# A change to a kernel

A Trainium2 kernel in Tile. Each change is traced through the code before it is run; then its result is given, and at the end why.

## The inputs

From the reference program:

~~~python
D_MODEL = 2048
BATCH = 1
SEQ = 128
DEPTH = 1
DEC_BATCH = 1
DEC_SEQ = 256
PAST_LEN = 128
GRID_W = 64
HEAD_DIM = 128
N_HEADS_A = 8
W_A = N_HEADS_A * HEAD_DIM
GROUP_DIM = 128
N_GROUPS_F = 4
W_F = N_GROUPS_F * GROUP_DIM
N_GROUPS_C = 4
W_C = N_GROUPS_C * GROUP_DIM
CHUNK = 128
MAX_WIN_R = 8
WIN_C = 16
QBLK = 128
D_FF = 4 * D_MODEL
N_MOD = 6
IN_WIDTH = 3 * W_A + W_F + 2 * W_C + 3 * D_MODEL
RMS_EPS = 1e-6
kernel_name = "hybrid_natten_fnet_gmlp_diffusion_step"
_first_inputs = setup_inputs
_narrow_inputs = setup_inputs
~~~

The reference program's inputs, by name, type and shape:

~~~text
x_prompt: float32 [1, 128, 2048]
x_sample: float32 [1, 256, 2048]
cache_k: float32 [1, 1, 128, 8, 128]
cache_v: float32 [1, 1, 128, 8, 128]
c: float32 [1, 2048]
c_ctx: float32 [2048]
w_ada: float32 [1, 2048, 12288]
b_ada: float32 [1, 12288]
g_pre_mix: float32 [1, 2048]
g_post_mix: float32 [1, 2048]
g_pre_mlp: float32 [1, 2048]
g_post_mlp: float32 [1, 2048]
w_in: float32 [1, 2048, 10752]
rpb: float32 [1, 8, 15, 31]
g_sgu: float32 [1, 4, 128]
w_spatial: float32 [1, 4, 128, 128]
b_spatial: float32 [1, 4, 128]
w_br_a: float32 [1, 1024, 2048]
w_br_f: float32 [1, 512, 2048]
w_br_c: float32 [1, 512, 2048]
w_out: float32 [1, 2048, 2048]
w_mlp1: float32 [1, 2048, 8192]
w_mlp2: float32 [1, 8192, 2048]
~~~

## The kernel

This version passes the check below. Parts that the changes do not touch are left out, as marked.

~~~python
import math
from collections import deque
from contextlib import ExitStack
import numpy as np
import concourse.bass as bass
import concourse.tile as tile
from concourse import mybir
from concourse._compat import with_exitstack
from concourse.masks import make_identity
F32 = mybir.dt.float32
F32R = mybir.dt.float32r
AF = mybir.ActivationFunctionType
ALU = mybir.AluOpType
AX = mybir.AxisListType
P = 128
D = 2048
KT = D // P
TOK = 384
NT = 3
SEG = ((0, 0, 128), (1, 128, 384))
EPS = 1e-6
# ... lines 22 to 25 left out
OFF_Q, OFF_K, OFF_V, OFF_F, OFF_U, OFF_VG = 0, 1024, 2048, 3072, 3584, 4096
OFF_G = (4608, 4608 + 2048, 4608 + 4096)
@with_exitstack
def hybrid_layer_kernel(ctx: ExitStack, tc: tile.TileContext, I: dict, O: dict):
    nc = tc.nc
    PS = bass.MemoryType.PSUM
    cst = ctx.enter_context(tc.tile_pool(name="cst", bufs=1))
    area = ctx.enter_context(tc.tile_pool(name="area", bufs=1))
    wp = ctx.enter_context(tc.tile_pool(name="wp", bufs=3))
    tp = ctx.enter_context(tc.tile_pool(name="tp", bufs=2))
    pacc = ctx.enter_context(tc.tile_pool(name="pacc", bufs=6, space=PS))
    pmis = ctx.enter_context(tc.tile_pool(name="pmis", bufs=2, space=PS))
    dram = ctx.enter_context(tc.tile_pool(name="dram", bufs=1, space=bass.MemoryType.DRAM))
# ... lines 39 to 41 left out
    w_out = I["w_out"][0]
# ... lines 43 to 46 left out
    def acc_tile(name):
        return pacc.tile([P, 512], F32, tag="acc", name=name)
    def mis_tile(name):
        return pmis.tile([P, 512], F32, tag="mis", name=name)
    def tt(eng, out, a, b, op):
        eng.tensor_tensor(out=out, in0=a, in1=b, op=op)
    def f32(ap):
        return ap.bitcast(F32)
    def split(full, hi, lo):
        nc.scalar.copy(out=hi, in_=full)
        tt(nc.vector, lo, full, f32(hi), ALU.subtract)
    R_BUFS = 4
    H_BUFS = 4
    RED_AFTER = 4
    ADD_AFTER = 9
    N_EARLY = 6
    stream = []
    state = {"done": 0, "dma": 0}
    halves = deque()
    raws = {}
    late = deque()
    urgent = deque()
    side = deque()
    delayed = []
# ... lines 71 to 73 left out
    def emit_dma(i):
        _, w, k0, nk, c0, nc_ = stream[i][:6]
        if i < early["n"]:
            raw = early_raw[i % N_EARLY]
        else:
            raw = wp.tile([P, 1024], F32, tag="raw", name=f"raw{i}", bufs=R_BUFS)
# ... lines 80 to 84 left out
    def advance():
# ... lines 86 to 95 left out
        raw = raws.pop(i)
        if e[0] == "W":
            for hf in range(e[3] * e[5] // 512):
                hi = wp.tile([P, 512], F32R, tag="whi", name=f"whi{i}_{hf}", bufs=H_BUFS)
                lo = wp.tile([P, 512], F32R, tag="wlo", name=f"wlo{i}_{hf}", bufs=H_BUFS)
# ... lines 101 to 104 left out
    def next_half():
        while not halves:
            advance()
        h = halves.popleft()
        while len(halves) < H_BUFS - 2 and state["done"] < len(stream):
            advance()
        return h
    def slot():
        for _ in range(1 if len(late) <= 6 else 2 if len(late) <= 12 else 3):
# ... lines 114 to 124 left out
    def flush():
        while late:
            late.popleft()()
    def WA(w, nkt, c0):
        return [("W", w, k, 4, c0, 256) for k in range(0, nkt, 4)]
    def WB(w, k0, nkt, c0):
        return [("W", w, k, 2, c0, 512) for k in range(k0, k0 + nkt, 2)]
    ident = cst.tile([P, P], F32, name="ident")
    make_identity(nc, ident)
    ones = cst.tile([P, P], F32, name="ones")
    nc.vector.memset(ones, 1.0)
    mhalf = cst.tile([P, 16], F32, name="mhalf")
    nc.vector.memset(mhalf, -0.5)
    bT = cst.tile([P, 6, 16], F32, name="bT")
    cT = cst.tile([P, 32], F32, name="cT")
    vT = cst.tile([P, 52], F32, name="vT")
    silT = cst.tile([P, 2, 16], F32, name="silT")
# ... lines 142 to 149 stand in the diff
    g_pre_mlp = vT[:, 32:48]
    g_sgu = vT[:, 48:52]
    def bc2(v16):
        return v16.unsqueeze(1).to_broadcast([P, 2, v16.shape[1]])
    def rsqrt_mean(out, ssq, n, count):
        nc.vector.tensor_scalar(out=out, in0=ssq, scalar1=1.0 / count, scalar2=EPS,
                                op0=ALU.mult, op1=ALU.add)
        nc.gpsimd.tensor_tensor(out=out, in0=out, in1=mhalf[:, :n], op=ALU.pow)
    def rsqrt_add(out, ssq, part, n, count):
        nc.vector.scalar_tensor_tensor(out=out, in0=ssq, scalar=1.0 / count, in1=part, op0=ALU.mult, op1=ALU.add)
        nc.gpsimd.tensor_tensor(out=out, in0=out, in1=mhalf[:, :n], op=ALU.pow)
    def diag(dst, r):
        tt(nc.vector, dst, ident.unsqueeze(1).to_broadcast([P, NT, P]), r.unsqueeze(2).to_broadcast([P, NT, P]), ALU.mult)
    def nop():
        pass
    hA = area.tile([P, 2, 16, TOK], F32R, tag="A", name="hA")
    bx = area.tile([P, 16 * 386], F32, tag="B1", name="bx")
    er = [area.tile([P, 8 * 386], F32, tag=f"B2{c}", name=f"er{c}") for c in "ab"]
    S1 = area.tile([P, 4, 1536], F32, tag="S1", name="S1a")
    xT = area.tile([P, 16, TOK], F32, tag="S2", name="xT")
# ... lines 170 to 176 stand in the diff
    vb = tp.tile([P, P], F32, tag="sq", name="vbias")
    nc.sync.dma_start(out=vc[0:16, :], in_=row16(I["c_ctx"]))
    nc.scalar.dma_start(out=vc[16:32, :], in_=row16(I["c"][0]))
    nc.sync.dma_start(out=x_nat[:, 0, :], in_=I["x_prompt"][0])
    for t in range(2):
        nc.sync.dma_start(out=x_nat[:, 1 + t, :], in_=I["x_sample"][0, t * P:(t + 1) * P])
    nc.scalar.dma_start(out=vg_[0:16, :], in_=row16(I["g_pre_mix"][0]))
    nc.scalar.dma_start(out=vg_[16:32, :], in_=row16(I["g_post_mix"][0]))
    nc.scalar.dma_start(out=vg_[32:48, :], in_=row16(I["g_pre_mlp"][0]))
    nc.scalar.dma_start(out=vg_[48:52, :], in_=I["g_sgu"][0])
    nc.scalar.dma_start(out=vb[0:96, :], in_=row16(I["b_ada"][0]))
    pv = mis_tile("pv")
    nc.tensor.transpose(pv[:, 0:32], vc[0:32, :], ident[0:32, 0:32])
    nc.vector.tensor_copy(out=cT, in_=pv[:, 0:32])
    nc.scalar.activation(out=silT.rearrange("p v k -> p (v k)"), in_=cT, func=AF.Sigmoid)
    tt(nc.vector, silT.rearrange("p v k -> p (v k)"), silT.rearrange("p v k -> p (v k)"), cT, ALU.mult)
    mods = {}
    CHUNKS = [(1, 0, 4), (1, 4, 4), (1, 8, 4), (1, 12, 4), (0, 0, 4), (0, 4, 4), (0, 8, 4), (0, 12, 4)]
    def new_mod(i):
        if i < len(CHUNKS):
            mods[i] = mis_tile(f"sc{i}")
            nc.vector.memset(mods[i], 0.0)
    new_mod(0)
    def ada_pe(i, kk0):
        m, c0, nk = CHUNKS[i]
        wd = nk * P
        nr = 8 // nk
        def run(raw):
            ps = mods[i]
            for q in range(nr):
                k = kk0 + q
                r = raw[:, q * wd:(q + 1) * wd]
                g = 32 * (k % 4)
                nc.tensor.matmul(ps[g:g + 2, :wd], silT[:, :, k], r, start=k < 4, stop=k >= KT - 4)
            if kk0 + nr == KT:
                mod_ready(i)
# ... lines 213 to 222 stand in the diff
                elif m == 5:
                    if "t" not in a2bc:
                        a2bc["t"] = area.tile([P, 2, D], F32, tag="a2", name="a2")
                    accs[m, j] = [a2bc["t"][:, v, 512 * j:512 * (j + 1)] for v in range(2)]
                else:
                    if "t" not in evacuated:
                        evacuated["t"] = area.tile([P, 2, 2, 512], F32, tag="B2a", name="corr")
                    accs[m, j] = [evacuated["t"][:, int(m == "f"), v, :] for v in range(2)]
            acc = accs[m, j]
            for q in range(2):
                k = kk0 + q
                r = raw[:, q * 512:(q + 1) * 512]
                for v in range(2):
                    if k == 0:
                        nc.vector.tensor_scalar(out=acc[v], in0=r, scalar1=vec[:, v, 0:1],
                                                scalar2=None, op0=ALU.mult)
# ... lines 239 to 244 left out
    def row_sums(two):
        pb = mis_tile("sum")
# ... lines 247 to 249 left out
        row = tp.tile([P, 256], F32, tag="row", name="rowsum", bufs=1)
        nc.scalar.copy(out=row, in_=pb[:, 0:256])
        return row
    def row_out(row, name):
        dr = dram.tile([4, 256], F32, name=name)
        nc.gpsimd.dma_start(out=dr, in_=row.rearrange("(g r) n -> g r n", r=32)[:, 0, :])
        return dr.rearrange("(v h) n -> v (h n)", v=2)
    def row_in(dst, dr):
        for v in range(2):
            nc.gpsimd.dma_start(out=dst[v], in_=dr[v:v + 1, :].to_broadcast([P, 512]))
    def plus1_times(dst, m, g, s):
        nc.vector.scalar_tensor_tensor(out=dst[:, :, s], in0=modT[:, m, :, s], scalar=1.0,
                                       in1=bc2(g[:, s]), op0=ALU.add, op1=ALU.mult)
    def mod_done(m, j):
        s = slice(4 * j, 4 * j + 4)
        def red():
            last["row"] = row_sums(accs.pop((m, j)))
        def tr():
            pr = mis_tile(f"red{m}{j}")
            row = last.pop("row")
            for n in range(2):
                nc.tensor.transpose(pr[:, n * P:(n + 1) * P], row[:, n * P:(n + 1) * P], ident)
            last["red"] = pr
        def fin():
            dst = modT[:, m, :, s]
# ... lines 275 to 284 stand in the diff
        def load():
            for q, src in enumerate((I["b_ada"][0:1, 5 * D + 512 * j:5 * D + 512 * (j + 1)],
                                     I["g_post_mlp"][0:1, c])):
                a2bc[j, q] = tp.tile([P, 512], F32, tag="sq", name=f"bg{j}{q}")
                nc.gpsimd.dma_start(out=a2bc[j, q], in_=src.to_broadcast([P, 512]))
        two = [a2bc["t"][:, v, c] for v in range(2)]
        def red():
            accs.pop((5, j))
            a2bc["row"] = row_out(row_sums(two), f"gt2row{j}")
        def back():
            row_in(two, a2bc.pop("row"))
        def fin():
            for q, op in enumerate((ALU.add, ALU.mult)):
                tt(nc.vector, a2bc["t"][:, :, c], a2bc["t"][:, :, c],
                   a2bc[j, q].unsqueeze(1).to_broadcast([P, 2, 512]), op)
        return [load, red, back] + [nop] * 10 + [fin]
    def ADA(m, j):
        fin = (lambda: gt2_done(j)) if m == 5 else mod_done(m, j)
        return [("D", w_ada, k, 2, m * D + 512 * j, 512, ada_dve(m, j, k, fin, silT)) for k in range(0, KT, 2)]
    def corr_done(name):
        h = {}
        def red():
# ... lines 307 to 310 left out
        def add():
            dst, after = evacuated[name]
# ... lines 313 to 320 left out
    def CORR(name, c0):
        fin = corr_done(name)
        return [("D", w_in, k, 2, c0, 512, ada_dve(name, 0, k, fin, modT[:, 0])) for k in range(0, KT, 2)]
    NJ = 3
    last = {}
# ... lines 326 to 329 left out
    for _, k0, nk in CHUNKS[:CHUNKS.index((0, 0, 4))]:
# ... lines 331 to 334 left out
    for k in range(0, KT, 4):
        for p, c in enumerate(T_COLS):
            e_w.append(("W", w_in, k, 4, c, 256))
            work.extend([("t", p, k), ("t", p, k + 2)])
    SCHED = "ssssssssWH sssWCsssWCssWCh " + "WChshssWCsssWCssWCh " * 3 + "WChshsssWCssssWCh " * 3 + "WCHWCWCC"
    stream.extend((e_ada if ch == "s" else e_w).popleft() for ch in SCHED if ch in "sW")
    assert not e_ada and not e_w
    early["n"] = len(stream)
    main = WA(w_in, KT, OFF_K + 256)
    for c in (0, 256):
        main += WA(w_in, KT, OFF_Q + 512 + c)
    for c in (0, 256):
        main += WA(w_in, KT, OFF_K + 512 + c)
    main += WB(w_in, 0, KT, OFF_V + 512)
    main += WB(w_in, 0, KT, OFF_VG)
    for c in (0, 256):
        main += WA(w_in, KT, OFF_U + c)
    for p in range(8):
        for gi in range(3):
# ... lines 354 to 366 stand in the diff
    for i, e in enumerate(main):
        stream.append(e)
        if i in CORR_AT:
# ... lines 370 to 376 stand in the diff
        def run(raw):
            for q in range(2):
                tag, b0, nb = (("B1", 0, 6), ("B2a", 6, 3), ("B2b", 9, 3))[(k0 + q >= 6) + (k0 + q >= 9)]
                if tag not in last:
                    last[tag] = area.tile([P, 2, nb, 512], F32R, tag=tag, name=f"wz{tag}")
                k = k0 + q - b0
                last["w", k0 + q] = (last[tag][:, 0, k, :], last[tag][:, 1, k, :])
                split(raw[:, q * 512:(q + 1) * 512], *last["w", k0 + q])
        return ("D", w2, 48 + k0, 2, 1536, 512, run)
    mlp = []
    for qd in range(4):
        if qd == 0:
            for k in range(0, KT, 2):
                for p in range(NJ):
                    mlp.append(("W", w1, k, 2, 256 * p, 256))
# ... lines 392 to 404 left out
    dl = []
# ... lines 406 to 414 left out
        def run():
            pt = acc_tile(f"pxt{k}")
            for t in range(NT):
                nc.tensor.transpose(pt[:, t * P:(t + 1) * P], x_nat[:, t, k * P:(k + 1) * P], ident)
            if k % 2:
                nc.scalar.copy(out=xT[:, k, :], in_=pt[:, :TOK])
            else:
                nc.vector.tensor_copy(out=xT[:, k, :], in_=pt[:, :TOK])
        return run
    def sq_x(t):
        def run():
            nc.scalar.activation(out=S1.rearrange("p a n -> p (a n)")[:, t * D:(t + 1) * D], in_=x_nat[:, t, :],
                                 func=AF.Square, accum_out=st[:, t:t + 1])
# ... lines 428 to 433 left out
    def rs_bc2():
        pr0 = acc_tile("pr0")
        nc.tensor.matmul(pr0[:, :TOK], ones, last["dg0"].rearrange("p t n -> p (t n)"), start=True, stop=True)
        last["rbc"] = tp.tile([P, TOK], F32, tag="tb", name="rbc", bufs=1)
# ... lines 438 to 445 left out
    xtask.extend(sq_x(t) for t in range(NT))
    xtask.extend(do_xT(k) for k in range(5))
    xtask.append(rs_bc)
    xtask.extend(do_xT(k) for k in range(5, 10))
    xtask.append(rs_bc2)
    xtask.extend(do_xT(k) for k in range(10, KT))
    def mod_ready(i):
        m, c0, nk = CHUNKS[i]
        row = tp.tile([P, 512], F32, tag="sq", name=f"row{i}")
        nc.scalar.copy(out=row[:, :nk * P], in_=mods.pop(i)[:, :nk * P])
        new_mod(i + 1)
        def fin():
            pr = mis_tile(f"fin{i}")
# ... lines 459 to 477 left out
        for v, lo, hi in SEG:
# ... lines 479 to 484 left out
        nc.scalar.copy(out=hA[:, 0, k, :], in_=htmp[k])
# ... lines 486 to 488 left out
    def make_h(k, nk, shift):
        def a():
# ... lines 491 to 493 left out
            if nk == 2:
# ... lines 495 to 497 left out
        def b():
            h_lo(k + 1, shift)
            h_hi(k + 3, shift)
            h_lo(k + 2, shift)
            h_lo(k + 3, shift)
        return [a, b] if nk == 4 else [a]
    def of(x):
        return lambda p, k: x[:, p, k, :]
    src_h = of(hA)
    def mm3(out, wh, wl, xh, xl, start, stop):
# ... lines 508 to 527 stand in the diff
        xl = src(1, k)[:, t * P:(t + 1) * P]
        nc.tensor.matmul(ps[t], xh, hi, start=first, stop=False)
        nc.tensor.matmul(ps[t], xh, lo, start=False, stop=False)
        nc.tensor.matmul(ps[t], xl, hi, start=False, stop=last_)
# ... lines 532 to 542 stand in the diff
        ps = [acc_tile(f"{name}_{t}") for t in range(NT)]
        for k in range(nkt):
            h = next_half()
            mmB(ps, h, k_off + k, src, k == 0, k == nkt - 1)
            slot()
        late.extend(evac(ps))
    def tokv(u):
        return u.rearrange("p (t n) -> p t n", t=NT)
    def featv(u):
        return u.rearrange("p (n t) -> p n t", t=TOK)
    def evac_tok(dst, after=None):
        def one(ps, t):
            def run():
                nc.scalar.copy(out=dst[:, t, :], in_=ps[t])
                if after is not None and t == NT - 1:
                    after()
            return run
        return lambda ps: [one(ps, t) for t in range(NT)]
    def evac_feat(dst, n0, scale=None):
        def one(ps, n):
            def run():
                if scale is None:
                    nc.vector.tensor_copy(out=dst[:, n0 + n, :], in_=ps[n][:, :TOK])
                else:
                    nc.scalar.activation(out=dst[:, n0 + n, :], in_=ps[n][:, :TOK], func=AF.Copy, scale=scale)
# ... lines 568 to 578 left out
        ps = early_ps[kind, b]
        for kk in range(k, k + (1 if kind == "w" else 2)):
# ... lines 581 to 590 left out
    for ch in SCHED:
        if ch in "sW":
            advance()
            for _ in range(3):
                if xtask:
                    xtask.popleft()()
        elif ch in "Cc":
            consume()
            if ch == "C":
                consume()
        elif ch == "h" and todo:
            todo.popleft()()
        elif ch == "H":
# ... lines 604 to 618 stand in the diff
    S2 = area.tile([P, 4, 1536], F32, tag="S2", name="S2a")
    oA = area.tile([P, 2, 8, TOK], F32R, tag="B1", name="oA")
    oF = {}
    at2 = area.tile([P, 8 * 386], F32, tag="B2b", name="att2")
    v_u = (v0_u, tokv(S2[:, 0]))
    q_u = (q0_u, featv(S2[:, 1]))
    k_u = (k0_u, featv(S2[:, 2]))
    vg_u = tokv(S2[:, 3])
    u_u = featv(S1[:, 0])
    new_k = O["new_k"][0, 0].rearrange("s h d -> s (h d)")
# ... lines 629 to 633 left out
        def run():
            v_ready[g] = True
            nc.gpsimd.dma_start(out=new_v[:, 512 * g:512 * (g + 1)], in_=v_u[g][:, 0, :])
# ... lines 637 to 658 left out
    def do_ck(g):
        def run():
            pc = mis_tile(f"pck{g}")
            for h in range(4):
                nc.tensor.transpose(pc[:, h * P:(h + 1) * P], ckn[:, (4 * g + h) * P:(4 * g + h + 1) * P], ident)
            nc.vector.tensor_copy(out=ckT[:, 4 * g:4 * g + 4, :].rearrange("p h s -> p (h s)"), in_=pc)
# ... lines 665 to 678 left out
        def run():
            a()
            b()
        return run
    def put_o(po, dst, k):
        nc.scalar.copy(out=dst[:, 0, k, 0:TOK], in_=po)
# ... lines 685 to 707 left out
        def run():
            po = mis_tile(f"f3{g}")
            nc.tensor.matmul(po[:, 0:FC], dftc[:, 0, :], ft[:, 0:FC], start=True, stop=True)
            nc.tensor.matmul(po[:, FC:TOK], dftc[:, 1, :], ft[:, FC:TOK], start=True, stop=True)
            heads["f", g] = po
        return run
    def four4(g):
        def run():
            po = heads.pop(("f", g))
            nc.scalar.copy(out=ft[:, FC:TOK], in_=po[:, FC:TOK])
            for t0, n, c0, s0 in ((0, P, 0, FC), (P, 2 * P, 65, FC + 63)):
                h = n // 2
                cc, ss = po[:, c0 + 1:c0 + h], ft[:, s0:s0 + h - 1]
                nc.scalar.copy(out=fo[:, t0:t0 + h + 1:h], in_=po[:, c0:c0 + h + 1:h])
                tt(nc.vector, fo[:, t0 + 1:t0 + h], cc, ss, ALU.add)
                tt(nc.vector, fo[:, t0 + n - 1:t0 + h:-1], cc, ss, ALU.subtract)
            put_o(fo, oF["t"], g)
# ... lines 725 to 742 left out
    def att_max(h):
        def run():
            p0, p1 = heads.pop(h)
            s0 = tp.tile([P, 512], F32, tag="sq", name=f"s0_{h}")
            s1 = tp.tile([P, TOK], F32, tag="ta", name=f"s1_{h}", bufs=1)
# ... lines 748 to 759 left out
    def att_exp(h):
        def run():
            _, _, parts, n = soft[h]
            for i, s in enumerate(parts):
                nc.scalar.activation(out=s, in_=s, func=AF.Exp, bias=n[:, i:i + 1], accum_out=n[:, 4 + i:5 + i])
        return run
    def att_norm(h):
        def run():
            _, _, parts, n = soft[h]
            nc.vector.reciprocal(out=n[:, 8:11], in_=n[:, 4:7])
            for i, s in enumerate(parts):
                nc.vector.tensor_scalar(out=s, in0=s, scalar1=n[:, 8 + i:9 + i], scalar2=None, op0=ALU.mult)
        return run
    def att_t(h):
        def run():
            s0, s1, _, _ = soft.pop(h)
            pa = mis_tile(f"pa{h}")
            pb = mis_tile(f"pb{h}")
            for kt in range(4):
                nc.tensor.transpose(pa[:, kt * P:(kt + 1) * P], s0[:, kt * P:(kt + 1) * P], ident)
            for kt in range(3):
                c1 = (kt + 1) % 3 * P
                nc.tensor.transpose(pb[:, kt * P:(kt + 1) * P], s1[:, c1:c1 + P], ident)
            heads[h] = (pa, pb)
        return run
    def att_p(h):
        def run():
            pa, pb = heads.pop(h)
            nc.vector.tensor_copy(out=pt[:, :, 0:P], in_=pa.rearrange("p (k q) -> p k q", k=4))
            nc.scalar.copy(out=pt[:, 0:3, P:256], in_=pb[:, :TOK].rearrange("p (k q) -> p k q", k=3))
# ... lines 790 to 792 left out
        def run():
            assert v_ready[g]
            po = mis_tile(f"po{h}")
            c = slice(hh * P, (hh + 1) * P)
            nc.tensor.matmul(po[:, 0:P], v_u[g][:, 0, c], pt[:, 3, 0:P], start=True, stop=True)
            nc.tensor.matmul(po[:, P:TOK], v_u[g][:, 1, c], pt[:, 0, :], start=True, stop=False)
            nc.tensor.matmul(po[:, P:TOK], v_u[g][:, 2, c], pt[:, 1, :], start=False, stop=False)
            nc.tensor.matmul(po[:, P:TOK], cv[:, h * P:(h + 1) * P], pt[:, 2, :], start=False, stop=True)
            heads[h] = po
# ... lines 802 to 805 left out
        def run():
            pk = mis_tile(f"pk{g}")
            for hh in range(4):
                nc.tensor.transpose(pk[:, hh * P:(hh + 1) * P], k_u[g][:, hh, 0:P], ident)
            kn = tp.tile([P, 512], F32, tag="sq", name=f"kn{g}")
            nc.scalar.copy(out=kn, in_=pk)
            nc.gpsimd.dma_start(out=new_k[:, 512 * g:512 * (g + 1)], in_=kn)
# ... lines 813 to 834 left out
    def v_ssq(t):
        def run():
            nc.scalar.activation(out=gct, in_=vg_u[:, t, :], func=AF.Square)
            nc.vector.tensor_reduce(out=st[:, 4 * t:4 * t + 4], in_=gct.rearrange("p (g d) -> p g d", g=4),
                                    axis=AX.X, op=ALU.add)
# ... lines 840 to 843 left out
        def run():
            v3 = vg_u[:, t, :].rearrange("p (g d) -> p g d", g=4)
            tt(nc.vector, v3, v3, st[:, 12 + 4 * t:16 + 4 * t].unsqueeze(2).to_broadcast([P, 4, P]), ALU.mult)
        return run
    def gate1(g):
        def run():
            pg = mis_tile(f"pg{g}")
            for t in range(NT):
                nc.tensor.matmul(pg[:, t * P:(t + 1) * P], vg_u[:, t, g * P:(g + 1) * P], wsT[:, g, :],
                                 start=True, stop=True)
            heads["g", g] = pg
# ... lines 855 to 905 left out
    src_m = lambda p, k: mt[p][:, k, :]
    src_o = lambda p, k: oA[:, p, k, :] if k < 8 else oF["t"][:, p, k - 8, :] if k < 12 else gt["o"][:, p, k - 12, :]
    sigs = {}
    SIG = (("ta", 1), ("tb", 1)), (("z", 2), ("z", 2)), (("sq", 2), ("sq", 2))
    def sig_evac(gi):
        def one(ps, n):
            def run():
                tag, bufs = SIG[gi][n]
                s = tp.tile([P, TOK], F32, tag=tag, name=f"sig{gi}{n}", bufs=bufs)
                nc.scalar.activation(out=s, in_=ps[n][:, :TOK], func=AF.Sigmoid)
                sigs[gi, n] = s
            return run
        return lambda ps: [one(ps, n) for n in range(2)]
    def br_evac(p, gi):
        def mul(ps, n):
            def run():
                s = sigs[gi, n]
                tt(nc.vector, s, ps[n][:, :TOK], s, ALU.mult)
                if gi:
                    tt(nc.vector, sigs[0, n], sigs[0, n], s, ALU.add)
            return run
        def hi(n):
            return lambda: nc.scalar.copy(out=mt[0][:, 2 * p + n, :], in_=sigs[0, n])
        def lo(n):
            return lambda: tt(nc.vector, mt[1][:, 2 * p + n, :], sigs[0, n], f32(mt[0][:, 2 * p + n, :]), ALU.subtract)
        def tasks(ps):
            t = [mul(ps, n) for n in range(2)]
            if gi == 2:
                t += [nop, hi(0), both(lo(0), hi(1)), lo(1)]
            return t
        return tasks
    u_ready.append(True)
    for p in range(8):
        for gi in range(3):
            blockA(f"g{gi}_{p}", src_h, KT, sig_evac(gi))
        for gi, (nk, off) in enumerate(((8, 0), (4, 8), (4, 12))):
            assert "att1" in progress
            if p == 0 and gi == 2:
                while side:
                    side.popleft()()
# ... lines 946 to 1073 stand in the diff
            def run():
                dst = accn[:, t, c]
                if qd == 0:
                    nc.scalar.copy(out=dst, in_=ps[t])
                else:
                    tt(nc.vector, dst, ps[t], dst, ALU.add)
                if qd == 3:
                    nc.scalar.activation(out=ps[t], in_=dst, func=AF.Square, accum_out=ssq3[:, t, n:n + 1])
                    if n < 3:
                        tt(nc.vector, dst, dst, a2bc["t"][:, min(t, 1), c], ALU.mult)
# ... lines 1084 to 1127 stand in the diff
    for k in range(2 * NZ, KT):
        last["w", k] = next_half()
    for t in range(NT):
        for k in range(KT):
            mmB1(ps3, last["w", k], k, src_f, t, k == 0, k == KT - 1)
        if t == 0:
            flush()
    outs = (O["y_prompt"][0], O["y_sample"][0, 0:P], O["y_sample"][0, P:2 * P])
    for t in range(NT):
        nc.vector.tensor_reduce(out=st[:, 12 + t:13 + t], in_=ssq3[:, t, 0:3], axis=AX.X, op=ALU.add)
        nc.vector.tensor_scalar(out=st[:, 8 + t:9 + t], in0=st[:, 12 + t:13 + t], scalar1=1.0 / D, scalar2=EPS,
                                op0=ALU.mult, op1=ALU.add)
    for t in range(NT):
        w2_evac(3, 3)(ps3)[t]()
        y3 = tp.tile([P, 512], F32, tag="sq", name=f"y3_{t}")
        tt(nc.vector, y3, accn[:, t, 1536:2048], a2bc["t"][:, min(t, 1), 1536:2048], ALU.mult)
# ... lines 1144 to 1152 stand in the diff
        "g_pre_mlp", "g_post_mlp", "w_in", "rpb", "g_sgu", "w_spatial", "b_spatial", "w_br_a", "w_br_f", "w_br_c",
        "w_out", "w_mlp1", "w_mlp2"]
_OUTS = [("y_prompt", (1, 128, 2048)), ("y_sample", (1, 256, 2048)),
         ("new_k", (1, 1, 128, 8, 128)), ("new_v", (1, 1, 128, 8, 128))]
def _constants():
    def dft(n):
        i = np.arange(n)
        a = 2.0 * np.pi * ((i[:, None] * i[None, :]) % n) / n
        return np.cos(a) / np.sqrt(n), np.sin(a) / np.sqrt(n)
    cn, sn = dft(256)
# ... lines 1163 to 1172 left out
def kernel(**inputs):
# ... lines 1174 to 1176 left out
    arrays, I, O = {}, {}, {}
    given = {name: np.ascontiguousarray(inputs[name]) for name in _INS}
    given.update(_constants())
    for name, a in given.items():
        arrays[f"in_{name}_dram"] = a
        I[name] = nc.dram_tensor(f"in_{name}_dram", a.shape, mybir.dt.from_np(a.dtype), kind="ExternalInput").ap()
    for name, shape in _OUTS:
        O[name] = nc.dram_tensor(f"out_{name}_dram", shape, F32, kind="ExternalOutput").ap()
# ... lines 1185 to 1189 left out
~~~

## The check

Each version is built for the chip and then run in the instruction-level simulator with its race detector on. The run must end, and the outputs must be finite and agree with the reference within bounds. A version can fail by a data race, a semaphore race, a deadlock, NaN or inf, wrong values, a read of memory that it has not written, or a refusal by the build. The simulator fills memory that was never written with NaN and refuses most reads of bytes that still belong to an earlier tile. Tile gives a tile its slot at its first write; tiles of one tag take their slots in the order in which the code first writes them, while other ready work may be reordered; a deadlock over slots is found when the kernel is built.

## Change 1, to the kernel above

~~~diff
--- before.py
+++ after.py
@@ -142,8 +142,10 @@
     modT = cst.tile([P, 6, 2, 16], F32, name="modT")
     A1 = cst.tile([P, 2, 16], F32, name="A1")
     A2 = cst.tile([P, 2, 16], F32, name="A2")
-    a1 = cst.tile([P, 2, 16], F32, name="a1")
+    a1 = cst.tile([P, 4, 2, 4], F32, name="a1")
     st = cst.tile([P, 32], F32, name="st")
+    ssq1 = cst.tile([P, NT, 5], F32, name="ssq1")
+    ssq2 = cst.tile([P, NT, 4], F32, name="ssq2")
     ssq3 = cst.tile([P, NT, 4], F32, name="ssq3")
     g_pre_mix = vT[:, 0:16]
     g_post_mix = vT[:, 16:32]
@@ -170,7 +172,6 @@
     x_nat = bx[:, 0:NT * D].rearrange("p (t d) -> p t d", t=NT)
     xn = bx[:, 0:NT * D].rearrange("p (k t) -> p k t", t=TOK)
     early_raw = [er[i // 3][:, i % 3 * 1024:(i % 3 + 1) * 1024] for i in range(N_EARLY)]
-    spill = dram.tile([P, 16, TOK], F32, name="spill")
     row16 = lambda v: v.rearrange("(k p) -> k p", p=P)
     vc = tp.tile([P, P], F32, tag="ta", name="vc", bufs=1)
     vg_ = tp.tile([P, P], F32, tag="tb", name="vgains", bufs=1)
@@ -213,10 +214,16 @@
         return ("D", w_ada, kk0, nr, m * D + P * c0, wd, run)
     accs = {}
     adr = {}
+    a1bc = {}
     def ada_dve(m, j, kk0, on_done, vec):
         def run(raw):
             if (m, j) not in accs:
-                if m in (2, 3, 4):
+                if m == 2:
+                    if "t" not in a1bc:
+                        assert not delayed and not urgent
+                        a1bc["t"] = area.tile([P, 2, D], F32, tag="a2", name="a1b")
+                    accs[m, j] = [a1bc["t"][:, v, 512 * j:512 * (j + 1)] for v in range(2)]
+                elif m in (3, 4):
                     if "t" not in adr:
                         adr["t"] = area.tile([P, 2, 2, 512], F32, tag="a2", name="adr")
                     accs[m, j] = [adr["t"][:, j % 2, v, :] for v in range(2)]
@@ -275,10 +282,21 @@
             tt(nc.vector, dst.rearrange("p v (h n) -> p v h n", h=2), last.pop("red")[:, 0:256].rearrange("p (n v h r) -> p v h n r", n=2, v=2, h=2)[:, :, :, :, 0],
                bT[:, m, s].rearrange("p (h n) -> p h n", h=2).unsqueeze(1).to_broadcast([P, 2, 2, 2]), ALU.add)
             if m == 2:
-                tt(nc.vector, a1[:, :, s], dst, bc2(g_post_mix[:, s]), ALU.mult)
+                tt(nc.vector, a1[:, j], dst, bc2(g_post_mix[:, s]), ALU.mult)
             if m == 4:
                 plus1_times(A2, 4, g_pre_mlp, s)
-        return lambda: [red, nop, tr, fin]
+        def back1():
+            pr = mis_tile(f"a1r{j}")
+            nc.tensor.transpose(pr[0:8, 0:P], a1[:, j].rearrange("p v n -> p (v n)"), ident)
+            row = tp.tile([P, 256], F32, tag="row", name=f"a1row{j}", bufs=1)
+            nc.scalar.copy(out=row[0:8, 0:P], in_=pr[0:8, 0:P])
+            dr = dram.tile([8, P], F32, name=f"a1d{j}")
+            nc.gpsimd.dma_start(out=dr, in_=row[0:8, 0:P])
+            last["a1"] = dr.rearrange("(v n) p -> v (n p)", v=2)
+        def back2():
+            row_in([a1bc["t"][:, v, 512 * j:512 * (j + 1)] for v in range(2)], last.pop("a1"))
+            a1bc[j] = True
+        return lambda: [red, nop, tr, fin] + ([nop, back1, back2] if m == 2 else [])
     a2bc = {}
     def gt2_done(j):
         c = slice(512 * j, 512 * (j + 1))
@@ -354,13 +372,32 @@
             main += WA(w_in, KT, OFF_G[gi] + 256 * p)
         for gi, nk in enumerate((8, 4, 4)):
             main += WA(w_br[gi], nk, 256 * p)
-    for p in range(8):
-        main += WA(w_out, KT, 256 * p)
-    DL, DE = 62, 196
+    for n in range(3):
+        main += WB(w_out, 0, KT, 512 * n)
+    main += WA(w_out, KT, 1536)
+    wy = {}
+    def y_entry(k0):
+        def run(raw):
+            for i in range(2):
+                k = k0 + 2 * i
+                tag, b0 = ("B2a", 0) if k < 6 else ("B2b", 6)
+                if tag not in wy:
+                    wy[tag] = area.tile([P, 2, 6, 256], F32R, tag=tag, name=f"wy{tag}")
+                hl = [wy[tag][:, p, k - b0:k - b0 + 2, :].rearrange("p k n -> p (k n)") for p in range(2)]
+                split(raw[:, i * 512:(i + 1) * 512], *hl)
+                for kk in range(2):
+                    wy[k + kk] = [x[:, kk * 256:(kk + 1) * 256] for x in hl]
+        return ("D", w_out, k0, 4, 1792, 256, run)
+    for i in range(3):
+        main.insert(len(main) - 14 + 4 * i, y_entry(4 * i))
+    main.append(("W", w_out, 12, 4, 1792, 256))
+    DL, DE = 62, 188
     CORR_AT = (0, 2, 3, 5, 6, 8, 9, 11, 13, 14, 16, 18, 20, 21, 23, 25)
     corr = deque(CORR("v0", OFF_V) + CORR("f", OFF_F))
     dl = []
-    for m in (2, 4, 3):
+    for m in (4, 3, 2):
+        if m == 2:
+            dl += [None] * 5
         for j in range(4):
             dl += ADA(m, j)
     di = 0
@@ -370,7 +407,8 @@
             stream.append(corr.popleft())
         want = min(max(0, len(dl) * (i + 1 - DL) // (DE - DL)), len(dl))
         while di < want:
-            stream.append(dl[di])
+            if dl[di]:
+                stream.append(dl[di])
             di += 1
     NZ = 6
     def z_entry(k0):
@@ -508,20 +546,20 @@
         nc.tensor.matmul(out, wh, xh, start=start, stop=False)
         nc.tensor.matmul(out, wh, xl, start=False, stop=False)
         nc.tensor.matmul(out, wl, xh, start=False, stop=stop)
-    def mmA(ps, half, k0, src, first, last_, width=TOK, nk=2):
+    def mmA(ps, half, k0, src, first, last_, cols=slice(0, TOK), nk=2):
         hi, lo = half
         h3 = hi.rearrange("p (k n) -> p k n", k=nk)
         l3 = lo.rearrange("p (k n) -> p k n", k=nk)
         for kk in range(nk):
             k = k0 + kk
-            xh = src(0, k)[:, 0:width]
-            xl = src(1, k)[:, 0:width]
+            xh = src(0, k)[:, cols]
+            xl = src(1, k)[:, cols]
             s0 = first and kk == 0
             s1 = last_ and kk == nk - 1
             for n in range(len(ps)):
                 wh = h3[:, kk, n * P:(n + 1) * P]
                 wl = l3[:, kk, n * P:(n + 1) * P]
-                mm3(ps[n][:, :width], wh, wl, xh, xl, s0, s1)
+                mm3(ps[n][:, cols], wh, wl, xh, xl, s0, s1)
     def mmB1(ps, half, k, src, t, first, last_):
         hi, lo = half
         xh = src(0, k)[:, t * P:(t + 1) * P]
@@ -532,11 +570,11 @@
     def mmB(ps, half, k, src, first, last_):
         for t in range(NT):
             mmB1(ps, half, k, src, t, first, last_)
-    def blockA(name, src, nkt, evac, k_off=0, width=TOK):
+    def blockA(name, src, nkt, evac, k_off=0):
         ps = [acc_tile(f"{name}_{n}") for n in range(2)]
         for k in range(0, nkt, 2):
             h = next_half()
-            mmA(ps, h, k_off + k, src, k == 0, k == nkt - 2, width)
+            mmA(ps, h, k_off + k, src, k == 0, k == nkt - 2)
             slot()
         late.extend(evac(ps))
     def blockB(name, src, nkt, evac, k_off=0):
@@ -604,15 +642,11 @@
             while todo:
                 todo.popleft()()
     assert not work and not todo and not xtask
-    def spill_x(k):
-        return lambda: nc.scalar.dma_start(out=spill[:, k:k + 2, :], in_=xT[:, k:k + 2, :])
     at = area.tile([P, 4096], F32, tag="a2", name="att")
     ckn = at[:, 0:1024]
     cv = at[:, 1024:2048]
     def load_cache(dst, name):
         return lambda: nc.scalar.dma_start(out=dst, in_=I[name][0, 0].rearrange("s h d -> s (h d)"))
-    n_spill = KT // 2
-    side.extend(spill_x(2 * i) for i in range(n_spill))
     side.extend([load_cache(ckn, "cache_k"), load_cache(cv, "cache_v")])
     blockA("k01", src_h, KT, evac_feat(k0_u, 2))
     assert len(side) <= 2
@@ -946,128 +980,120 @@
                 mt[0] = area.tile([P, 16, TOK], F32R, tag="S2", name="mH")
                 mt[1] = area.tile([P, 16, TOK], F32R, tag="S1", name="mL")
             blockA(f"b{gi}_{p}", src_o, nk, br_evac(p, gi), k_off=off)
-    yx = area.tile([P, 2, 16, TOK], F32, tag="A", name="yx")
+    yx = area.tile([P, 2, NT, D], F32, tag="A", name="yx")
     ya = yx[:, 0]
     xr = yx[:, 1]
+    xs = (I["x_prompt"][0], I["x_sample"][0, 0:P], I["x_sample"][0, P:2 * P])
+    def load_x(t, c):
+        return lambda: nc.sync.dma_start(out=xr[:, t, c:c + 1024], in_=xs[t][:, c:c + 1024])
+    for t in range(NT):
+        for c in (0, 1024):
+            side.extend([nop] * 5)
+            side.append(load_x(t, c))
+    def y_sq(ps, t, n):
+        return lambda: nc.scalar.activation(out=ps, in_=ps, func=AF.Square, accum_out=ssq1[:, t, n:n + 1])
+    def y_sc(ps, t, c):
+        def run():
+            assert c.start // 512 in a1bc
+            tt(nc.vector, ya[:, t, c], ps, a1bc["t"][:, min(t, 1), c], ALU.mult)
+        return run
+    def y_evac(n, c):
+        w = c.stop - c.start
+        return lambda ps: [f for t in range(NT) for f in (y_sc(ps[t][:, :w], t, c), y_sq(ps[t][:, :w], t, n))]
+    for n in range(3):
+        blockB(f"y{n}", src_m, KT, y_evac(n, slice(512 * n, 512 * (n + 1))))
+    ps = [acc_tile(f"y3_{t}")[:, 0:256] for t in range(NT)]
     for k in range(0, KT, 2):
-        side.extend([nop] * 5)
-        side.append(lambda k=k: nc.sync.dma_start(out=xr[:, k:k + 2, :], in_=spill[:, k:k + 2, :]))
-    ysum = {}
-    def y_sq(p, ps, n):
-        def run():
-            k = 2 * p + n
-            if k == 0:
-                ysum["t"] = tp.tile([P, TOK], F32, tag="ta", name="sqa", bufs=1)
-                nc.scalar.activation(out=ysum["t"], in_=ps[n][:, :TOK], func=AF.Square)
-            else:
-                sq = tp.tile([P, TOK], F32, tag="sq", name=f"ysq{k}")
-                nc.scalar.activation(out=sq, in_=ps[n][:, :TOK], func=AF.Square)
-                if k >= KT - 2:
-                    ysum["pair"].append(sq)
-                else:
-                    tt(nc.vector, ysum["t"], ysum["t"], sq, ALU.add)
-        return run
-    def y_sc(p, ps, n):
-        def run():
-            k = 2 * p + n
-            for v, lo, hi in SEG:
-                nc.vector.tensor_scalar(out=ya[:, k, lo:hi], in0=ps[n][:, lo:hi], scalar1=a1[:, v, k:k + 1],
-                                        scalar2=None, op0=ALU.mult)
-        return run
-    def y_evac(p):
-        return lambda ps: [f(p, ps, n) for f in (y_sq, y_sc) for n in range(2)]
-    for p in range(7):
-        blockA(f"y{p}", src_m, KT, y_evac(p))
-    def colsum(pc, sq, first, last_):
-        for t in range(NT):
-            nc.tensor.matmul(pc[:, t:t + 1], sq[:, t * P:(t + 1) * P], ones[:, 0:1], start=first, stop=last_)
-    def rstd_bc(pb, r):
-        for t in range(NT):
-            nc.tensor.matmul(pb[:, t * P:(t + 1) * P], r[:, t:t + 1].to_broadcast([P, P]), ident, start=True, stop=True)
-    ps7 = [acc_tile(f"y7_{n}") for n in range(2)]
-    for k in range(0, KT - 2, 2):
-        mmA(ps7, next_half(), k, src_m, k == 0, False)
+        h = next_half()
+        for kk in range(2):
+            mmB(ps, [x[:, 256 * kk:256 * (kk + 1)] for x in h], k + kk, src_m, k + kk == 0, k + kk == KT - 1)
         slot()
+    late.extend(y_evac(3, slice(1536, 1792))(ps))
+    for k in (12, 14):
+        h = next_half()
+        for kk in range(2):
+            wy[k + kk] = [x[:, 256 * kk:256 * (kk + 1)] for x in h]
+    ps4 = [acc_tile(f"y4_{t}")[:, 0:256] for t in range(NT)]
+    c4 = slice(1792, 2048)
+    def y4(t, ks, first=False, last_=False):
+        for k in ks:
+            mmB1(ps4, wy[k], k, src_m, t, first and k == ks[0], last_ and k == ks[-1])
+    def y4_fin(t):
+        sq = tp.tile([P, 512], F32, tag="sq", name=f"ysq{t}")
+        nc.scalar.activation(out=sq[:, 0:256], in_=ps4[t], func=AF.Square, accum_out=ssq1[:, t, 4:5])
+        y_sc(ps4[t], t, c4)()
+        rsqrt_add(st[:, t:t + 1], ssq1[:, t, 4:5], st[:, 3 + t:4 + t], 1, D)
+    def x2_f(t):
+        for n in range(4):
+            c = slice(512 * n, 512 * (n + 1))
+            nc.vector.scalar_tensor_tensor(out=ya[:, t, c], in0=ya[:, t, c], scalar=st[:, t:t + 1], in1=xr[:, t, c],
+                                           op0=ALU.mult, op1=ALU.add)
+            nc.scalar.activation(out=xr[:, t, c], in_=ya[:, t, c], func=AF.Square, accum_out=ssq2[:, t, n:n + 1])
+    def r2_f(t):
+        nc.vector.tensor_reduce(out=st[:, 6 + t:7 + t], in_=ssq2[:, t, :], axis=AX.X, op=ALU.add)
+        rsqrt_mean(st[:, 9 + t:10 + t], st[:, 6 + t:7 + t], 1, D)
+    def hn_f(t):
+        for n in range(4):
+            c = slice(512 * n, 512 * (n + 1))
+            nc.scalar.activation(out=xr[:, t, c], in_=ya[:, t, c], func=AF.Copy, scale=st[:, 9 + t:10 + t])
+    hn_t = {}
+    def tr_f(t, g):
+        hn_t[t, g] = mis_tile(f"hn{t}{g}")
+        for i in range(4):
+            c = 512 * g + P * i
+            nc.tensor.transpose(hn_t[t, g][:, i * P:(i + 1) * P], xr[:, t, c:c + P], ident)
+    h2t = {}
+    def src_h2(p, k):
+        return h2t["a"][:, p, k, :] if k < 8 else h2t[k // 4][:, p, k % 4, :]
+    def ev_f(t, g):
+        v = min(t, 1)
+        ph = hn_t.pop((t, g))
+        full = tp.tile([P, 512], F32, tag="sq", name=f"hf{t}{g}")
+        for i in range(4):
+            k = 4 * g + i
+            nc.vector.tensor_scalar(out=full[:, i * P:(i + 1) * P], in0=ph[:, i * P:(i + 1) * P], scalar1=A2[:, v, k:k + 1],
+                                    scalar2=modT[:, 3, v, k:k + 1], op0=ALU.mult, op1=ALU.add)
+        dst = h2t["a"][:, :, 4 * g:4 * g + 4] if g < 2 else h2t[g]
+        hl = [dst[:, p, :, t * P:(t + 1) * P] for p in range(2)]
+        split(full.rearrange("p (k n) -> p k n", k=4), *hl)
+    y4(0, range(KT), True, True)
     flush()
-    hi, lo = (x.rearrange("p (k n) -> p k n", k=2) for x in next_half())
-    pc1 = mis_tile("r1c")
-    ysum["pair"] = []
-    for n in range(2):
-        for kk in range(2):
-            k = KT - 2 + kk
-            mm3(ps7[n][:, :TOK], hi[:, kk, n * P:(n + 1) * P], lo[:, kk, n * P:(n + 1) * P], src_m(0, k), src_m(1, k),
-                False, kk == 1)
-        if n:
-            tt(nc.vector, ysum["t"], ysum["t"], ysum["pair"][0], ALU.add)
-            colsum(pc1[:, 0:NT], ysum["t"], True, True)
-            nc.vector.tensor_scalar(out=st[:, 4:7], in0=pc1[:, 0:NT], scalar1=1.0 / D, scalar2=EPS,
-                                    op0=ALU.mult, op1=ALU.add)
-        y_sq(7, ps7, n)()
-    pc2 = mis_tile("r1d")
-    colsum(pc2[:, 0:NT], ysum["pair"][1], True, True)
-    rsqrt_add(st[:, 0:3], pc2[:, 0:3], st[:, 4:7], 3, D)
-    for n in range(2):
-        y_sc(7, ps7, n)()
-    r1 = mis_tile("r1")
-    rstd_bc(r1, st[:, 0:3])
     while urgent or side:
         (urgent or side).popleft()()
     assert not delayed and state["done"] >= mlp_start
-    h2t = [area.tile([P, 2, 8, 388], F32R, tag="B1", name="h2a"),
-           area.tile([P, 2, 4, 388], F32R, tag="B2a", name="h2b"),
-           area.tile([P, 2, 4, 388], F32R, tag="B2b", name="h2c")]
-    def src_h2(p, k):
-        return h2t[0][:, p, k, :] if k < 8 else h2t[k // 4 - 1][:, p, k % 4, :]
-    sq2 = tp.tile([P, TOK], F32, tag="ta", name="sq2", bufs=1)
-    for hb, b0, nb in ((h2t[0], 0, 8), (h2t[1], 8, 4), (h2t[2], 12, 4)):
-        sh2 = modT[:, 3, :, b0:b0 + nb].rearrange("p v k -> p k v")
-        nc.scalar.copy(out=hb[:, 0, :, TOK:386], in_=sh2)
-        tt(nc.vector, hb[:, 1, :, TOK:386], sh2, f32(hb[:, 0, :, TOK:386]), ALU.subtract)
-    xT2 = area.tile([P, 16, TOK], F32, tag="S1", name="xT2")
-    def x2_a(k):
-        tt(nc.vector, ya[:, k, :], ya[:, k, :], r1[:, :TOK], ALU.mult)
-        tt(nc.vector, xT2[:, k, :], xr[:, k, :], ya[:, k, :], ALU.add)
-    def x2_b(k):
-        for v, lo, hi in SEG:
-            nc.scalar.activation(out=src_h2(0, k)[:, lo:hi], in_=xT2[:, k, lo:hi], func=AF.Copy, scale=A2[:, v, k:k + 1])
-    def x2_c(k):
-        for v, lo, hi in SEG:
-            nc.vector.scalar_tensor_tensor(out=src_h2(1, k)[:, lo:hi], in0=xT2[:, k, lo:hi], scalar=A2[:, v, k:k + 1],
-                                           in1=f32(src_h2(0, k)[:, lo:hi]), op0=ALU.mult, op1=ALU.subtract)
-    def x2_d(k):
-        if k == 0:
-            nc.scalar.activation(out=sq2, in_=xT2[:, k, :], func=AF.Square)
-        else:
-            sq = tp.tile([P, TOK], F32, tag="z", name=f"xsq{k}")
-            nc.scalar.activation(out=sq, in_=xT2[:, k, :], func=AF.Square)
-            tt(nc.vector, sq2, sq2, sq, ALU.add)
+    for t in range(NT):
+        nc.vector.tensor_reduce(out=st[:, 3 + t:4 + t], in_=ssq1[:, t, 0:4], axis=AX.X, op=ALU.add)
+        nc.vector.tensor_scalar(out=st[:, 3 + t:4 + t], in0=st[:, 3 + t:4 + t], scalar1=1.0 / D, scalar2=EPS,
+                                op0=ALU.mult, op1=ALU.add)
+    y4_fin(0)
+    x2_f(0)
+    y4(1, range(KT), True, True)
+    r2_f(0)
+    hn_f(0)
+    y4_fin(1)
+    x2_f(1)
+    k2 = (12, 13, 14, 15) + tuple(range(12))
+    y4(2, k2[:9], True, False)
+    tr_f(0, 0)
+    y4(2, k2[9:], False, True)
+    h2t["a"] = area.tile([P, 2, 8, TOK], F32R, tag="B1", name="h2a")
+    h2t[2] = area.tile([P, 2, 4, TOK], F32R, tag="B2a", name="h2b")
+    h2t[3] = area.tile([P, 2, 4, TOK], F32R, tag="B2b", name="h2c")
+    x2 = area.tile([P, NT, D], F32, tag="S1", name="x2")
     accn = area.tile([P, NT, D], F32, tag="S2", name="accn")
     def ff_evac(p):
         def fin(ps):
-            z, sb = {}, {}
+            z = {}
             def t1(n):
                 z[n] = tp.tile([P, TOK], F32, tag="z", name=f"z{p}{n}")
-                sb[n] = tp.tile([P, 2], F32, tag="sb", name=f"sb{p}{n}")
-                tt(nc.vector, z[n], ps[n][:, :TOK], r2, ALU.mult)
-                nc.scalar.copy(out=sb[n], in_=ps[n][:, TOK:386])
-            def t2(n):
-                for v, lo, hi in SEG:
-                    nc.scalar.activation(out=z[n][:, lo:hi], in_=z[n][:, lo:hi], func=AF.Relu, bias=sb[n][:, v:v + 1])
+                nc.scalar.activation(out=z[n], in_=ps[n][:, :TOK], func=AF.Relu)
             def t3(n):
                 nc.scalar.activation(out=ff[:, 0, 2 * p + n, :], in_=z[n], func=AF.Square)
                 tt(nc.vector, z[n], z[n], z[n], ALU.mult)
             def t4(n):
                 tt(nc.vector, ff[:, 1, 2 * p + n, :], z[n], f32(ff[:, 0, 2 * p + n, :]), ALU.subtract)
-            return [lambda f=f, n=n: f(n) for f in (t1, t2, t3, t4) for n in range(2)]
+            return [lambda f=f, n=n: f(n) for f in (t1, t3, t4) for n in range(2)]
         return fin
-    x2v = xT2.rearrange("p k (t n) -> p k t n", t=NT)
-    def do_x2(k):
-        def run():
-            pt_ = mis_tile(f"px2{k}")
-            for t in range(NT):
-                nc.tensor.transpose(pt_[:, t * P:(t + 1) * P], xT2[:, k, t * P:(t + 1) * P], ident)
-            nc.scalar.copy(out=xT2[:, k, :], in_=pt_[:, :TOK])
-        return run
     def w2_evac(qd, n):
         c = slice(512 * n, 512 * (n + 1))
         def one(ps, t):
@@ -1084,44 +1110,57 @@
             return run
         return lambda ps: [one(ps, t) for t in range(NT)]
     ps0 = [[acc_tile(f"m0{p}_{n}") for n in range(2)] for p in range(NJ)]
-    def x2_run(**ks):
-        for f, k in ks.items():
-            if k < KT:
-                dict(a=x2_a, b=x2_b, c=x2_c)[f](k)
-    x2_run(a=0)
-    x2_run(a=1, b=0)
-    x2_run(b=1, c=0)
-    x2_run(a=2, b=2, c=1)
-    for k in range(0, KT, 2):
+    first = [(0, 0), (0, 1), (0, 2), (2, 0)]
+    while len(halves) < len(first):
+        advance()
+    held = [halves.popleft() for _ in first]
+    def m0(t):
+        for (k, p), h in zip(first, held):
+            mmA(ps0[p], h, k, src_h2, k == 0 and t == 0, False, slice(t * P, (t + 1) * P))
+    ev_f(0, 0)
+    y4_fin(2)
+    x2_f(2)
+    r2_f(1)
+    hn_f(1)
+    m0(0)
+    tr_f(1, 0)
+    ev_f(1, 0)
+    tr_f(0, 1)
+    r2_f(2)
+    hn_f(2)
+    ev_f(0, 1)
+    m0(1)
+    tr_f(2, 0)
+    ev_f(2, 0)
+    tr_f(1, 1)
+    ev_f(1, 1)
+    m0(2)
+    tr_f(2, 1)
+    ev_f(2, 1)
+    for t in range(NT):
+        nc.gpsimd.dma_start(out=x2[:, t, :], in_=ya[:, t, :])
+    fill = deque((t, g) for g in (2, 3) for t in range(NT))
+    for k in range(2, KT, 2):
         for p in range(NJ):
-            mmA(ps0[p], next_half(), k, src_h2, k == 0, k == KT - 2, 386)
-            if k == 0:
-                x2_run(**(dict(a=3, c=2), dict(a=4, b=3), dict(a=5, b=4, c=3))[p])
-            elif p < 2:
-                x2_run(a=k + 4 + p, b=k + 3 + p, c=k + 2 + p)
-            if p == 2:
-                for kd in range(0 if k == 0 else k + 2, min(k + 4, KT)):
-                    x2_d(kd)
-            if k == KT - 2 and p < 2:
-                r2s = mis_tile(f"r2{p}")
-                if p == 0:
-                    colsum(r2s, sq2, True, True)
-                    rsqrt_mean(st[:, 0:3], r2s[:, 0:3], 3, D)
-                else:
-                    rstd_bc(r2s, st[:, 0:3])
+            if (k, p) in first:
+                continue
+            if fill and hn_t:
+                ev_f(*next(iter(hn_t)))
+            mmA(ps0[p], next_half(), k, src_h2, False, k == KT - 2)
+            if fill:
+                tr_f(*fill.popleft())
+                if not fill:
+                    ev_f(*next(iter(hn_t)))
     ff = area.tile([P, 2, 16, TOK], F32R, tag="A", name="ff")
     src_f = of(ff)
-    r2 = tp.tile([P, TOK], F32, tag="tb", name="r2", bufs=1)
-    nc.vector.tensor_copy(out=r2, in_=r2s[:, :TOK])
     for p in range(NJ):
         late.extend(ff_evac(p)(ps0[p]))
     late.popleft()()
     late.popleft()()
-    side.extend(do_x2(k) for k in range(KT))
     for qd in range(4):
         for p in range(8):
             if qd or p >= NJ:
-                blockA(f"m{qd}{p}", src_h2, KT, ff_evac(p), width=386)
+                blockA(f"m{qd}{p}", src_h2, KT, ff_evac(p))
         for n in range(4 if qd < 3 else 3):
             blockB(f"z{qd}{n}", src_f, KT, w2_evac(qd, n))
     ps3 = [acc_tile(f"zl{t}") for t in range(NT)]
@@ -1144,9 +1183,9 @@
         rsqrt_add(st[:, 12 + t:13 + t], ssq3[:, t, 3:4], st[:, 8 + t:9 + t], 1, D)
         for n in range(4):
             c = slice(512 * n, 512 * (n + 1))
-            o = accn[:, t, c].rearrange("p (k n) -> p k n", n=P)
-            i0 = o if n < 3 else y3.rearrange("p (k n) -> p k n", n=P)
-            nc.vector.scalar_tensor_tensor(out=o, in0=i0, scalar=st[:, 12 + t:13 + t], in1=x2v[:, 4 * n:4 * n + 4, t, :],
+            o = accn[:, t, c]
+            i0 = o if n < 3 else y3
+            nc.vector.scalar_tensor_tensor(out=o, in0=i0, scalar=st[:, 12 + t:13 + t], in1=x2[:, t, c],
                                            op0=ALU.mult, op1=ALU.add)
             (nc.sync if n % 2 == 0 else nc.scalar).dma_start(out=outs[t][:, c], in_=accn[:, t, c])
 _INS = ["x_prompt", "x_sample", "cache_k", "cache_v", "c", "c_ctx", "w_ada", "b_ada", "g_pre_mix", "g_post_mix",
~~~

### Trace

1. Hunks in order.
- cst: `a1` becomes [P,4,2,4]; `ssq1` and `ssq2` are new.
- DRAM `spill` is removed.
- `ada_dve`: m == 2 gets its own tile `a1b` in tag "a2".
- `mod_done`: `back1` and `back2` take `a1` through PE, tag "row" and DRAM into broadcast rows.
- Stream: w_out becomes WB x3, WA and a last W; `y_entry` D entries go to tags B2a/B2b; `dl` is reordered with five None; DE is 188.
- `mmA` takes `cols`; `blockA` loses width.
- Spill tasks leave `side`.
- The y phase is token-major: `yx` in "A", `ps4`, `h2t`, `x2` in "S1"; `ff_evac` loses `t2` and "sb".
- m0 runs on held halves by token column; transposes fill the k loop.
- The tail reads `x2[:, t, c]`.

2. Stream length. Before w_out, main holds 5 WA (20), 2 WB (16), 2 WA (8), then 8 x (12 + 4) = 128, so 172 entries. Adding 24 and 4 gives 200. The inserts go to 200-14=186, 201-14+4=191 and 202-14+8=196, all before the four WA entries. The last W makes 204. Each `y_entry` covers k0..k0+3: k0=0 gives k 0 and 2 in B2a; k0=4 gives k 4 in B2a and k 6 in B2b; k0=8 gives 8 and 10 in B2b. Local indices stay at 0..5. Each tile is 2*6*256*4 = 12288 bytes against 8*386*4 = 12352 for the tag. Are `oF` or `gt` still needed in these tags? Index 186 is inside y1, and the branch blocks that read `src_o` end at 171, with a lookahead of a few halves. Closed.

3. Modulation timing. `dl` has 96+5 = 101 items over 126 trips. Item 63, the last of m=3, is released at i+1-62 = 80; item 69, the first of m=2, at 88. Eight main entries of two halves lie between, about 16 slots for [red, nop, tr, fin]. Does `assert not delayed and not urgent` hold? The body of `slot` is left out, but four tasks against 16 slots leave room. The ends of j=0..3 come at i = 158, 168, 178, 187. y0's evacuation starts after 179, y1's after 187, y2's later, and y3's needs j=3 with a whole y2 block (16 slots) for its seven tasks. `assert c.start // 512 in a1bc` looks satisfied; 1792//512 is 3 as well.

4. Broadcast. `a1[:, j]` is [P,2,4]; `dst` and `bc2(g_post_mix[:, s])` have the same shape. The transpose of [P,8] gives rows v*4+n. The DRAM view "(v n) p -> v (n p)" puts feature 512j+128n+p in place. `row_in` overwrites the accumulators after `row_sums` has read them. Can tag "row" (bufs=1) have `a1row` written between a later `red` and its `tr`? The groups end about ten main entries apart, more than seven tasks. Closed by that spacing.

5. y0..y2. `y_evac` gives six tasks, sc before sq per t, so Square in place in PSUM comes after the product is taken. These are fp32 writes, legal for ScalarE; the DVE operation has one PSUM input. Acc tiles: y0 three, y1 three, y2 reuses y0 after 16 slots. y3 reuses y1's; `ps4` reuses y2's, whose six tasks have the eight `slot()` calls of y3. The last sums: `ssq1` columns 0..3 come from the four blocks, column 4 from `y4_fin`. `reduce` over 0:4 follows `flush()`, so all four are written. `rsqrt_add` uses sum/D+EPS in st[3+t] plus column 4 over D. Correct.

6. `yx` in "A": 2*3*2048*4 = 49152 bytes, the same as hA. Its first write is a `load_x` from `side`, queued after all gate blocks that read hA. Remaining loads are drained by `while urgent or side` before `x2_f(0)`. Six loads of 1024 columns cover all of `xr`.

7. Half slots. In y3 each W gives two halves. After the pop of half 12, `halves` holds 14 and is topped up with m(0,0); after 14, m(0,1). w1 entries give one half each. So four whi slots are 12, 14, m00, m01. Do m02 and m20 overwrite wy[12..15] while needed? They are advanced in `while len(halves) < len(first)`, after y4(2) is fully emitted. `k2` starts with 12..15, so the slots free early. PE work of y4(2) needs only `wy`, `mt` and the interleaved `tr_f(0, 0)`, whose `hn_f(0)` is already emitted on ScalarE. No cycle.

8. y4 flags: y4(2) starts only at k=12 and stops only at k=11; each `ps4[t]` is its own bank.

9. Does a DMA or D entry claim tag "a2" while `a1b` is still read by `y4_fin(2)`? That happens if an ADA(5) entry sits among the first four mlp W entries; then `a2` would wait on a release that follows it. The placement of ADA(5) is in lines left out. The printed part only shows w1 entries appended first; this stays a residual risk.

10. m0 by token columns. For t=0, `k == 0 and t == 0` gives start for each bank. Does t=1 accumulate stale sums, having no start? The Trainium skill's PSUM page states that `first_mm` clears the bits of the whole 2 KiB bank over the quadrants written, and later matmuls overwrite where a bit is clear. M is 128, so all quadrants are cleared; columns 128..383 are untouched until their own first matmul. Each column group overwrites, then adds. No second start occurs in that bank, since the loop passes False. The (2,0) half is skipped later by `(k, p) in first`. Correct.

11. Bank order for `ps0`: three reuse y3's (flushed), three reuse ps4. `y4_fin(2)`, the last reader of ps4[2], is emitted before `m0(0)`. Good.

12. h2 producers. g=0 and g=1 for t=0,1,2 are all evacuated before the loop; m0(t) follows ev_f(t,0) each time. In the loop: k2p1 tr(0,2); k2p2 ev(0,2), tr(1,2); k4p0 ev(1,2), tr(2,2); k4p1 ev(2,2), tr(0,3); k4p2 ev(0,3), tr(1,3); k6p0 ev(1,3), tr(2,3), ev(2,3). k=8 first reads h2t[2], k=12 h2t[3]: both complete. B2a and B2b are first rewritten there, after the last read of `wy`. At most one `hn_t` is live of two mis banks. `x2_f` leaves squares in `xr`, then `hn_f` rewrites it from `ya` before the transposes.

13. Arithmetic: `hn` times A2 plus modT[:,3] equals the former scaled product plus shift. All of A2 and shift come from m=4 and 3, finished before m=2. `ff_evac` applies Relu, then the square and its low part; z (bufs=2) is reused only after `t4` of the previous p. `x2` by SBUF-to-SBUF DMA is 24576 bytes, equal to S1; its reads of `ya` precede the first write of `ff`, and the tag's slot waits for them. mL's last reader is y4(2).

14. Tail: `x2[:, t, c]`, `accn[:, t, c]` and `y3` are all [P,512]. Removed names `r2`, `xT2`, `sb`, `spill` have no printed reader left. The tiles in cst grow by 27 floats per partition, and two small "sb" slots go: negligible.

15. Weighing. No printed line leads to a failure. The riskiest new access is the startless matmul into columns 128..383 of `ps0`, closed by the single `k == 0 and t == 0` start over the bank. Residual risks are the unseen ADA(5) placement against `a1b` and the scheduling asserts. The forecast is a pass.

Verdict before the run: it passes the check (chance of passing: 80 in 100).

### Result

The version passed the check. It also gave the right result on a Trainium2 chip.

## Why change 1 passed

A near version deadlocked:

~~~text
DeadlockException: Deadlock detected!
Tile whi412_0_10188 (needed by I-10190, InstTensorCopy from kernel.py::56) is waiting for a slot of tag 'whi' of pool 'wp' (bufs=4); all of that tag's slots are held by whi408_0_9956, whi409_0_9962, whi410_0_10176, whi411_0_10182.
Tile raw416_10192 (needed by I-10193, InstDMACopy from kernel.py::80) is waiting for a slot of tag 'raw' of pool 'wp' (bufs=4); all of that tag's slots are held by raw412_9960, raw413_10174, raw414_10180, raw415_10186.
If the tiles on a line above must be live at the same time, raise bufs= for their tag or give some of them another tag.
  line 1222, in kernel: with tile.TileContext(nc) as tc:
~~~

From that version to this one:

~~~diff
--- before.py
+++ after.py
@@ -1112,8 +1112,10 @@
     ps0 = [[acc_tile(f"m0{p}_{n}") for n in range(2)] for p in range(NJ)]
     first = [(0, 0), (0, 1), (0, 2), (2, 0)]
-    held = [next_half() for _ in first]
+    while len(halves) < len(first):
+        advance()
+    held = [halves.popleft() for _ in first]
     def m0(t):
         for (k, p), h in zip(first, held):
-            mmA(ps0[p], h, k, src_h2, k == 0, False, slice(t * P, (t + 1) * P))
+            mmA(ps0[p], h, k, src_h2, k == 0 and t == 0, False, slice(t * P, (t + 1) * P))
     ev_f(0, 0)
     y4_fin(2)
~~~

The tightest place is the set of four held halves, because tag `whi` has `H_BUFS = 4` slots. Once half 14 is popped, `halves` holds two w1 halves. `while len(halves) < len(first)` adds two more, and `halves.popleft()` takes all four without a top-up.

The near version called `next_half()`, which refills to `H_BUFS - 2` = 2 after each pop, so it asks for up to six live halves. Its message shows this: `whi412_0_10188` waits while `whi408` to `whi411` hold every slot. Those four are the halves the `m0` matmuls must read. The likely cycle is that the scalar copy filling the fifth half is written before the scalar copy inside `ev_f(0, 0)`. `m0(0)` needs that second copy, and only the `m0` calls free a slot. The `raw416` wait follows from the same stall.

In this version the next `advance()` comes after `m0(2)` is written. The deciding rule is the slot count in the code and message.

The same hunk fixes `start`. By the skill's PSUM page, a first matmul clears the bits of the whole 2 KiB bank. The near version's extra starts at t=1 and t=2 would therefore make the next full-width matmul into each bank overwrite columns 0 to 255, losing their early sums. That effect was not run, since the build stopped first. `k == 0 and t == 0` prevents it.

The trace in hindsight. The forecast was right. Step 10 decided the `start` flags. Step 7 placed the extra advances after y4(2), but never checked that `popleft()` skips the refill to two, nor that no fifth half precedes `m0(2)`; the main slot risk was thus only half closed.

Step 3 is false in "y1's after 187": the insert at 186 moves y1's last W entry to 188. Its conclusion stands.

Steps 3 and 9 leaned on left-out lines: the body of `slot` and the placement of `ADA(5)`. The pass settles both doubts: the asserts held, and no deadlock over tag "a2" arose.

To carry over. When a change holds several prefetched tiles at once, count the held tiles plus whatever the fetch helper refills against the tag's slots, up to the first instruction that frees one. When one PSUM bank is filled by column groups on the same partitions that are open at once, check that only the first matmul in it has `start`.
